# A change to a kernel

A Trainium2 kernel in raw Bass. Each change is traced through the code before it is run; then its result is given, and at the end why.

## The inputs

From the reference program:

~~~python
D_MODEL = 2048
BATCH = 1
SEQ = 256
DEPTH = 1
CHUNK = 64
NORM_EPS = 1e-6
ATT_HEADS = 16
ATT_KV_HEADS = 4
ATT_HEAD_DIM = 64
ATT_GROUP = ATT_HEADS // ATT_KV_HEADS
ATT_WIDTH = ATT_HEADS * ATT_HEAD_DIM
ATT_KV_WIDTH = ATT_KV_HEADS * ATT_HEAD_DIM
WINDOW = 128
WINDOW_CHUNKS = WINDOW // CHUNK
ROPE_THETA = 10000.0
RWKV_HEADS = 16
RWKV_HEAD_DIM = 64
RWKV_WIDTH = RWKV_HEADS * RWKV_HEAD_DIM
DECAY_LORA = 96
AAA_LORA = 96
GATE_LORA = 256
LN_X_EPS = 64e-5
RWKV_SHIFT_WIDTH = 3 * RWKV_WIDTH + DECAY_LORA + AAA_LORA + GATE_LORA
ATT_IN_WIDTH = ATT_WIDTH + 2 * ATT_KV_WIDTH
GATE_WIDTH = 2 * D_MODEL
IN_WIDTH = ATT_IN_WIDTH + RWKV_SHIFT_WIDTH + GATE_WIDTH
MEM_LEN = 256
X_HEADS = 4
X_HEAD_DIM = 128
X_WIDTH = X_HEADS * X_HEAD_DIM
FFN_HIDDEN = -(-8 * D_MODEL // (3 * 256)) * 256
kernel_name = 'chunk_causal_hybrid_swa_rwkv7_block'
~~~

The reference program's inputs, by name, type and shape:

~~~text
x: float32 [1, 256, 2048]
mem: float32 [1, 256, 2048]
positions: int32 [1, 256]
norm_mix: float32 [1, 2048]
w_in: float32 [1, 2048, 9152]
att_q_norm: float32 [1, 64]
att_k_norm: float32 [1, 64]
att_sinks: float32 [1, 16]
w_att_o: float32 [1, 1024, 2048]
rwkv_mu: float32 [1, 3520]
rwkv_w0: float32 [1, 1024]
rwkv_w2: float32 [1, 96, 1024]
rwkv_a0: float32 [1, 1024]
rwkv_a2: float32 [1, 96, 1024]
rwkv_g2: float32 [1, 256, 1024]
rwkv_k_k: float32 [1, 1024]
rwkv_k_a: float32 [1, 1024]
rwkv_r_k: float32 [1, 16, 64]
rwkv_lnx_w: float32 [1, 1024]
rwkv_lnx_b: float32 [1, 1024]
w_rwkv_o: float32 [1, 1024, 2048]
w_mix_out: float32 [1, 2048, 2048]
norm_cross: float32 [1, 2048]
norm_mem: float32 [1, 2048]
w_xq: float32 [1, 2048, 512]
w_xkv: float32 [1, 2048, 1024]
x_q_norm: float32 [1, 128]
x_k_norm: float32 [1, 128]
w_xo: float32 [1, 512, 2048]
norm_ffn: float32 [1, 2048]
w_ffn_in: float32 [1, 2048, 11264]
w_ffn_out: float32 [1, 5632, 2048]
~~~

## The kernel

This version passes the check below. Parts that the changes do not touch are left out, as marked.

~~~python
import numpy as np
import concourse.bass as bass
from concourse import mybir
from contextlib import ExitStack
F = mybir.dt.float32
R = mybir.dt.float32r
U8 = mybir.dt.uint8
I32 = mybir.dt.int32
ALU = mybir.AluOpType
ACT = mybir.ActivationFunctionType
AX = mybir.AxisListType.X
P = 128
S = 256
TT = S // P
D = 2048
KD = D // P
NC = 512
KW = 2
CH = 64
NCH = S // CH
HD = 64
AH, AKV = 16, 4
AW, AKW = AH * HD, AKV * HD
RW = 1024
DL, AL, GL = 96, 96, 256
SHIFT = 3 * RW + DL + AL + GL
LW = DL + AL + GL
ATT_IN = AW + 2 * AKW
PAIRS = RW // P
XH, XD = 4, 128
FH = 5632
KF = FH // P
EPS = 1e-6
LN_EPS = 64e-5
DECAY = float(np.exp(-0.5))
LEVELS = 6
RING = 4
LEAD = 3
PROJ = {}
# ... lines 40 to 46 left out
TILES = _t
C_ID, C_STRICT, C_INCL, C_ONES, C_STACK, C_FREQ, C_RESET = 0, 128, 256, 384, 512, 576, 608
C_N = C_RESET + S
T_MU, T_W0, T_A0, T_KK, T_KA, T_RK, T_LNW, T_LNB = 0, 24, 32, 40, 48, 56, 64, 72
T_MIX, T_CROSS, T_MEM, T_FFN, T_XQ, T_XK, T_MUL = 80, 96, 112, 128, 144, 145, 146
TWO_PI = 2 * np.pi
def two_pi_parts():
    rest, parts = TWO_PI, []
    for _ in range(3):
        m, e = np.frexp(rest)
        part = float(np.ldexp(np.floor(m * 256), int(e) - 8))
        parts.append(part)
        rest -= part
    return parts + [float(np.float32(rest))]
class Own:
    def __init__(self, eng, sem):
        self.eng, self.sem, self.base, self.n, self.start = eng, sem, 0, 0, 0
    def link(self, ins):
        ins.then_inc(self.sem, 1)
        self.n += 1
        self.eng.wait_ge(self.sem, self.base + self.n)
    def enter(self, i, per):
        self.start, self.per = self.base + self.n, per
        self.base, self.n = i * per + self.start, 0
    def leave(self, ins, i, trips):
        assert self.per > self.n
        ins.then_inc(self.sem, self.per - self.n)
        self.eng.wait_ge(self.sem, self.start + self.per + i * self.per)
        self.base, self.n = self.start + trips * self.per, 0
def block_kernel(nc, a, out):
    ctx = ExitStack()
    with ctx:
        def sb(name, shape, dt=F, stack=ctx):
            return stack.enter_context(nc.sbuf_tensor(name, shape, dt))
        def sem(name):
            return ctx.enter_context(nc.semaphore(name))
        pn_dram = nc.dram_tensor("rkv_scratch", [S, 3 * RW], F, kind="Internal").ap()
        raw = sb("raw", [P, RING, KW, NC])
        whi = sb("whi", [P, RING, KW, NC], R)
        wlo = sb("wlo", [P, RING, KW, NC], R)
        ahi = sb("ahi", [P, KD, S], R)
        alo = sb("alo", [P, KD, S], R)
        cst = sb("cst", [P, C_N])
        lvl = sb("lvl", [P, 2 * LEVELS, P], U8)
        tab = sb("tab", [P, 2, P])
        small = sb("small", [P, 64])
        tabf = tab[:, :, :].rearrange("p a b -> p (a b)")
        ident = cst[:, C_ID:C_ID + P]
        ones_bd = cst[:, C_ONES:C_ONES + P]
        mid = ExitStack()
        yhi = sb("yhi", [P, 8, S], R, mid)
        ylo = sb("ylo", [P, 8, S], R, mid)
        st = ExitStack()
        gates = sb("gates", [P, TT, 2 * D], F, st)
        s0 = ExitStack()
        x0 = sb("x0", [P, TT, D], F, s0)
        xn0 = sb("xn0", [P, TT, D], F, s0)
        rows = sb("rows", [P, 2, P], F, s0)
        s0.close()
        s1 = ExitStack()
        txw = sb("txw", [DL, S], F, s1)
        txa = sb("txa", [AL, S], F, s1)
        txg = sb("txg", [P, 2, S], F, s1)
        w2b = sb("w2b", [DL, P], F, s1)
        a2b = sb("a2b", [AL, P], F, s1)
        g2b = sb("g2b", [P, 2, P], F, s1)
        s2 = ExitStack()
        stage = sb("stage", [P, 2, TT, NC], F, s2)
        lor = sb("lor", [P, TT, LW], F, s2)
        lT = sb("lT", [P, 4, S + 1], F, s2)
        ldif = sb("ldif", [P, 4, S], F, s2)
        s2.close()
        s3 = ExitStack()
        prm = sb("prm", [P, 10], F, s3)
        blk = sb("blk", [P, TT, 3, P], F, s3)
        dif = sb("dif", [P, 3, S], F, s3)
        pT = sb("pT", [P, 3, S + 1], F, s3)
        rkv = sb("rkv", [P, 3, S], F, s3)
        vecs = {n: sb("v_" + n, [P, S], F, s3) for n in
                ("sw", "a", "g", "kraw", "sq", "L", "Lx", "pinc", "pinv", "pexc", "nrm", "kk", "b", "k2")}
        bd = {n: sb("bd_" + n, [P, NCH, P], F, s3) for n in ("a", "b", "k", "r", "v")}
        mabT = sb("mabT", [P, NCH, P], F, s3)
        makT = sb("makT", [P, NCH, P], F, s3)
        nrkT = sb("nrkT", [P, NCH, P], F, s3)
        nrbT = sb("nrbT", [P, NCH, P], F, s3)
        bn = sb("bn", [P, NCH, P], F, s3)
        kn = sb("kn", [P, NCH, P], F, s3)
        vst = sb("vst", [P, NCH, HD], F, s3)
        inv = sb("inv", [P, NCH, P], F, s3)
        invT = sb("invT", [P, NCH, P], F, s3)
        xs = sb("xs", [P, NCH, P], F, s3)
        wu = sb("wu", [P, 2, HD], F, s3)
        state = sb("state", [P, HD], F, s3)
        sdec = sb("sdec", [P, HD], F, s3)
        yc = sb("yc", [P, NCH, HD], F, s3)
        ln = sb("ln", [P, 4, NCH], F, s3)
        s3.close()
        s1.close()
        s4 = ExitStack()
        ohi = sb("ohi", [P, 8, S], R, s4)
        olo = sb("olo", [P, 8, S], R, s4)
        s5 = ExitStack()
        qkv = sb("qkv", [P, TT, ATT_IN], F, s5)
        qT = sb("qT", [HD, AH + AKV, S], F, s5)
        vev = sb("vev", [P, 2, AKW], F, s5)
# ... lines 152 to 161 left out
        r2 = sb("r2", [P, AW + AKW], F, s6)
        hs = sb("hs", [P, AH + AKV], F, s6)
        s6.close()
        s7 = ExitStack()
        sc = [sb(f"sc{t}", [P, 4, P], F, s7) for t in range(TT)]
        pr = sb("pr", [P, 4, P], F, s7)
        prT = sb("prT", [P, 4, P], F, s7)
        sm = sb("sm", [P, 4, 4], F, s7)
        s7.close()
        s5.close()
        s4.close()
        st.close()
        s9 = ExitStack()
        h = sb("h", [P, TT, D], F, s9)
        s10 = ExitStack()
        xn = sb("xn", [P, TT, D], F, s10)
        memn = sb("memn", [P, TT, D], F, s10)
        kvn = sb("kvn", [P, TT, 2 * NC], F, s10)
        xqn = sb("xqn", [P, TT, NC], F, s10)
        xtmp = sb("xtmp", [P, NC], F, s10)
        kxT = sb("kxT", [P, XH, S], F, s10)
        qxT = sb("qxT", [P, XH, S], F, s10)
        sx = sb("sx", [P, XH, S], F, s10)
        pxT = sb("pxT", [P, XH, TT, P], F, s10)
        xst = sb("xst", [P, 8, XH], F, s10)
        s10.close()
        s9.close()
        mid.close()
        s11 = ExitStack()
        fsg = sb("fsg", [P, TT, NC], F, s11)
        fact = sb("fact", [P, TT, NC], F, s11)
        fout = sb("fout", [P, TT, NC], F, s11)
        sb("ffn_gap", [P, TT, NC], F, s11)
        sb("residual_place", [P, TT, D], F, s11)
        fhi = sb("fhi", [P, KF, S], R, s11)
        s12 = ExitStack()
        xf = sb("xf", [P, TT, D], F, s12)
        s12.close()
        flo = sb("flo", [P, KF, S], R, s11)
        s11.close()
        pj = [[ctx.enter_context(nc.psum_tensor(f"pj{b}{t}", [P, NC], F)) for t in range(TT)] for b in range(2)]
        mb = [ctx.enter_context(nc.psum_tensor(f"mb{b}", [P, NC], F)) for b in range(4)]
        raw_full = [sem(f"raw_full{n}") for n in range(RING)]
        hi_ready, lo_ready = sem("hi_ready"), sem("lo_ready")
        w_used = sem("w_used")
        proj_evac = sem("proj_evac")
        const_in, rows_zero, rows_in, x_in = sem("const_in"), sem("rows_zero"), sem("rows_in"), sem("x_in")
        rows_T, tab_ready = sem("rows_T"), sem("tab_ready")
        sumsq, ms_ready, root_ready, xn_ready = sem("sumsq"), sem("ms_ready"), sem("root_ready"), sem("xn_ready")
        tr_done, act_hi, act_lo = sem("tr_done"), sem("act_hi"), sem("act_lo")
        dve_step, act_step, pool_step = sem("dve_step"), sem("act_step"), sem("pool_step")
        lor_T, lor_mixed, lor_act = sem("lor_T"), sem("lor_mixed"), sem("lor_act")
        stage_free = [sem(f"stage_free{b}") for b in range(2)]
        zeros_ready = sem("zeros_ready")
        blk_in, prm_ready, pair_done, lor_used = sem("blk_in"), sem("prm_ready"), sem("pair_done"), sem("lor_used")
        pair_T, pair_lor, lor_sig, k_sq, k_ss, ss_ready, norm_ready = [sem(n) for n in (
            "pair_T", "pair_lor", "lor_sig", "k_sq", "k_ss", "ss_ready", "norm_ready")]
        logs_ready, decays_ready, rk_ready, bonus_ready, bd_ready = [sem(n) for n in (
            "logs_ready", "decays_ready", "rk_ready", "bonus_ready", "bd_ready")]
        products, masked_T, inv_init, masked, flips, flips_out = [sem(n) for n in (
            "products", "masked_T", "inv_init", "masked", "flips", "flips_out")]
        x_done, x_out, y_done, inv_next = sem("x_done"), sem("x_out"), sem("y_done"), sem("inv_next")
        w_done, w_out, u_done, u_out, s_done, s_out, yp_done = [sem(n) for n in (
            "w_done", "w_out", "u_done", "u_out", "s_done", "s_out", "yp_done")]
        var_ready, std_ready, yn_ready, yT_done, y_ready, y_hi = [sem(n) for n in (
            "var_ready", "std_ready", "yn_ready", "yT_done", "y_ready", "y_hi")]
        att_in, trig_arg, trig_ready = sem("att_in"), sem("trig_arg"), sem("trig_ready")
        hs_ready, hr_ready, roped, q_T, q_out, v_even = [sem(n) for n in (
            "hs_ready", "hr_ready", "roped", "q_T", "q_out", "v_even")]
        scores, shifted, exped, probs, probs_T, probs_out, o_done, o_hi, o_lo = [sem(n) for n in (
            "scores", "shifted", "exped", "probs", "probs_T", "probs_out", "o_done", "o_hi", "o_lo")]
        h_in, mem_in = sem("h_in"), sem("mem_in")
        xh_arg, xh_root, xh_ready, xT_done, xT_out = [sem(n) for n in (
            "xh_arg", "xh_root", "xh_ready", "xT_done", "xT_out")]
        xs_done, xs_shift, xs_exp, xs_prob, xp_T, xp_out, xo_done, xo_hi, xo_lo = [sem(n) for n in (
            "xs_done", "xs_shift", "xs_exp", "xs_prob", "xp_T", "xp_out", "xo_done", "xo_hi", "xo_lo")]
        o_stored = sem("o_stored")
        block = ctx.enter_context(nc.Block())
        def t_val(n, i=0, per=0):
            return 16 * (n // RING + 1) + i * (16 * per // RING)
        @block.sync
        def _(sp):
            def load(ap, r0, c0, width, n, i=0, per=0):
                if n >= RING:
                    sp.wait_ge(lo_ready, n + 1 - RING + i * per)
                src = ap[r0:r0 + KW * P, :].rearrange("(k p) n -> p k n", p=P)
                src = src[:, :, c0] if isinstance(c0, slice) else src[:, :, bass.ds(c0, width)]
                sp.dma_start(raw[:, n % RING, :, 0:width], src).then_inc(raw_full[n % RING], 16)
            def straight(name, ap, c0, chunks, width=NC):
                base, _, per = PROJ[name]
                for c in range(chunks):
                    for t in range(per):
                        load(ap, t * KW * P, slice(c0 + c * NC, c0 + c * NC + width), width, base + c * per + t)
            def looped(name, ap, c0, chunks, body=1):
                base, _, per = PROJ[name]
                with sp.Fori(0, chunks // body) as i:
                    for c in range(body):
                        for t in range(per):
                            load(ap, t * KW * P, i * (body * NC) + (c0 + c * NC), NC, base + c * per + t,
                                 i, body * per)
            w_in = a["w_in"][0]
            straight("lora", w_in, ATT_IN + 3 * RW, 1, LW)
            looped("rkv", w_in, ATT_IN, 6)
            looped("gates", w_in, ATT_IN + SHIFT, PAIRS)
            looped("qkv", w_in, 0, 3)
            looped("rwkv_o", a["w_rwkv_o"][0], 0, 4)
            looped("att_o", a["w_att_o"][0], 0, 4)
            looped("mix", a["w_mix_out"][0], 0, 4)
            looped("xkv", a["w_xkv"][0], 0, 2)
            straight("xq", a["w_xq"][0], 0, 1)
            straight("xo", a["w_xo"][0], 0, 4)
            base, _, per = PROJ["ffn_in"]
            with sp.Fori(0, FH // NC) as i:
                for c in range(2):
                    for t in range(per):
                        load(a["w_ffn_in"][0], t * KW * P, i * NC + c * FH, NC, base + c * per + t, i, 2 * per)
            looped("ffn_out", a["w_ffn_out"][0], 0, 4, body=2)
            out_v = out[0].rearrange("(t p) d -> p t d", p=P)
            for c in range(4):
                sp.wait_ge(proj_evac, PROJ["ffn_out"][1] + c + 1)
                sp.dma_start(out_v[:, :, c * NC:(c + 1) * NC], h[:, :, c * NC:(c + 1) * NC]).then_inc(o_stored, 16)
            sp.wait_ge(o_stored, 16 * 4)
        @block.gpsimd
        def _(pool):
            own = Own(pool, pool_step)
            x_v = a["x"][0].rearrange("(t p) d -> p t d", p=P)
            pool.memset(rows[:, 1, :], 0.0).then_inc(rows_zero, 1)
            for t in range(TT):
                pool.dma_start(x0[:, t, :], x_v[:, t, :]).then_inc(x_in, 16)
            pool.dma_start(cst[:, :], a["constants"]).then_inc(const_in, 16)
            pool.dma_start(lvl[:, :, :], a["level_masks"]).then_inc(const_in, 16)
            mu = a["rwkv_mu"][0]
            vectors = [(T_MU, mu[0:3 * RW]), (T_W0, a["rwkv_w0"][0]), (T_A0, a["rwkv_a0"][0]),
                       (T_KK, a["rwkv_k_k"][0]), (T_KA, a["rwkv_k_a"][0]),
                       (T_RK, a["rwkv_r_k"][0].rearrange("h d -> (h d)")),
                       (T_LNW, a["rwkv_lnx_w"][0]), (T_LNB, a["rwkv_lnx_b"][0]),
                       (T_MIX, a["norm_mix"][0]), (T_CROSS, a["norm_cross"][0]), (T_MEM, a["norm_mem"][0]),
                       (T_FFN, a["norm_ffn"][0]), (T_XQ, a["x_q_norm"][0]), (T_XK, a["x_k_norm"][0]),
                       (T_MUL + 2, mu[3 * RW + DL + AL:SHIFT])]
            pool.wait_ge(rows_zero, 1)
            for r, v in vectors:
                n = v.shape[0] // P
                pool.dma_start(rows[r % P:r % P + n, r // P, :], v.rearrange("(n q) -> n q", q=P)).then_inc(rows_in, 16)
            for k in range(2):
                pool.dma_start(rows[T_MUL % P + k:T_MUL % P + k + 1, 1, 0:DL],
                               mu[3 * RW + k * DL:3 * RW + (k + 1) * DL].rearrange("(n q) -> n q", n=1))\
                    .then_inc(stage_free[k], 16)
            with pool.Fori(0, 3) as i:
                for b in range(2):
                    pool.wait_ge(proj_evac, PROJ["rkv"][1] + b + 1 + 2 * i)
                    dst = pn_dram.rearrange("(t p) n -> p t n", p=P)
                    pool.dma_start(dst[:, :, bass.ds(i * (2 * NC) + b * NC, NC)], stage[:, b, :, :])\
                        .then_inc(stage_free[b], 16)
            for b in range(2):
                pool.wait_ge(stage_free[b], 16 * 4)
            for n in ("a", "b", "k", "r", "v"):
                own.link(pool.memset(bd[n][:, :, :], 0.0))
            pool.memset(pT[:, :, 0:1], 0.0).then_inc(zeros_ready, 1)
            pool.wait_ge(lor_act, 1)
            with pool.Fori(0, PAIRS) as i:
                pool.wait_ge(pair_done, i + 1)
                src = pn_dram.rearrange("(t p) (m n) -> p t m n", p=P, m=3)
                for t in range(TT):
                    pool.dma_start(blk[:, t, :, :], src[:, t, :, bass.ds(i * P, P)]).then_inc(blk_in, 16)
                pool.dma_start(w2b[:, :], a["rwkv_w2"][0][:, bass.ds(i * P, P)]).then_inc(blk_in, 16)
                pool.dma_start(a2b[:, :], a["rwkv_a2"][0][:, bass.ds(i * P, P)]).then_inc(blk_in, 16)
                pool.dma_start(g2b[:, :, :], a["rwkv_g2"][0].rearrange("(k p) n -> p k n", p=P)[:, :, bass.ds(i * P, P)])\
                    .then_inc(blk_in, 16)
                pool.tensor_copy(prm[:, :], tab[:, 0, 0:80].rearrange("q (m b) -> q m b", b=8)[:, :, bass.ds(i, 1)]
                                 .rearrange("q m b -> q (m b)")).then_inc(prm_ready, 1)
            pool.wait_ge(pair_done, PAIRS + 1)
            pool.dma_start(posi[:, :], a["positions"][0].rearrange("(t p) -> p t", p=P),
                           allow_slow_non_contiguous=True).then_inc(att_in, 16)
            pool.dma_start(gq[:, 0, :], a["att_q_norm"][0:1, :].broadcast_to([P, HD])).then_inc(att_in, 16)
            pool.dma_start(gq[:, 1, :], a["att_k_norm"][0:1, :].broadcast_to([P, HD])).then_inc(att_in, 16)
            pool.dma_start(sink[:, :], a["att_sinks"][0:1, :].broadcast_to([P, AH])).then_inc(att_in, 16)
            pool.wait_ge(act_lo, 16)
            pool.dma_start(h[:, :, :], x_v).then_inc(h_in, 16)
            pool.dma_start(memn[:, :, :], a["mem"][0].rearrange("(t p) d -> p t d", p=P)).then_inc(mem_in, 16)
        @block.tensor
        def _(pe):
            mm, tr = nc.tensor.matmul, nc.tensor.transpose
            def chunk_units(hi, lo, name, c, width=NC, bank=None, i=0, body=0):
                base, first, per = PROJ[name]
                dst = pj[(first + c) % 2 if bank is None else bank]
                for t in range(per):
                    n = base + c * per + t
                    pe.wait_ge(lo_ready, n + 1 + i * (body * per))
                    for k in range(KW):
                        for tt in range(TT):
                            kt = KW * t + k
                            ah, al = (op[:, kt, tt * P:(tt + 1) * P] for op in (hi, lo))
                            wh, wl = (op[:, n % RING, k, 0:width] for op in (whi, wlo))
                            o = dst[tt][:, 0:width]
                            mm(o, ah, wh, start=kt == 0, stop=False)
                            mm(o, ah, wl, start=False, stop=False)
                            last = mm(o, al, wh, start=False, stop=kt == KW * per - 1)
                            if k == KW - 1 and tt == TT - 1:
                                last.then_inc(w_used, 1)
                            yield
            def chunk(hi, lo, name, c, width=NC, i=0, body=0):
                _, first, _ = PROJ[name]
                if first + c >= 2:
                    pe.wait_ge(proj_evac, first + c - 1 + i * body)
                for _ in chunk_units(hi, lo, name, c, width, None, i, body):
                    pass
            def transposes(q, src, width=D, k0=0, fixed=None, i=0, per=0):
                if q >= 4:
                    pe.wait_ge(act_lo, (q - 3 if fixed is None else q - fixed) + i * per)
                dst = mb[q % 4 if fixed is None else fixed]
                for k in range(2):
                    for t in range(TT):
                        last = tr(dst[:, k * S + t * P:k * S + (t + 1) * P],
                                  src[:, t, (k0 + k) * P:(k0 + k + 1) * P], ident)
                last.then_inc(tr_done, 1)
            pe.wait_ge(const_in, 32)
            pe.wait_ge(rows_in, 16 * 15)
            for b in range(2):
                pe.wait_ge(stage_free[b], 16)
            for k in range(2):
                last = tr(mb[3][:, k * P:(k + 1) * P], rows[:, k, :], ident)
            last.then_inc(rows_T, 1)
            pe.wait_ge(tab_ready, 1)
            pe.wait_ge(xn_ready, TT)
            for q in range(8):
                transposes(q, xn0, k0=2 * q)
            pe.wait_ge(act_lo, 8)
            chunk(ahi, alo, "lora", 0, LW)
            pe.wait_ge(proj_evac, 1)
            for k, (c0, w) in enumerate(((0, DL), (DL, AL), (DL + AL, P), (DL + AL + P, P))):
                for t in range(TT):
                    last = tr(mb[k // 2][0:w, (k % 2) * S + t * P:(k % 2) * S + (t + 1) * P], lor[:, t, c0:c0 + w], ident)
            last.then_inc(lor_T, 1)
            with pe.Fori(0, 3) as i:
                for c in range(2):
                    chunk(ahi, alo, "rkv", c, i=i, body=2)
            pe.wait_ge(lor_act, 1)
            with pe.Fori(0, PAIRS) as i:
                pe.wait_ge(proj_evac, PROJ["gates"][1] + i)
                units = chunk_units(ahi, alo, "gates", 0, bank=0, i=i, body=1)
                def fill(n):
                    for _ in range(n):
                        next(units)
                def per_chunk(dst, lhs, rhs):
                    for c in range(NCH):
                        last = mm(dst[:, c * P:(c + 1) * P], lhs[:, c, :], rhs[:, c, :], start=True, stop=True)
                    return last
                fill(2)
                pe.wait_ge(blk_in, i * 80 + 80)
                for m in range(3):
                    for t in range(TT):
                        last = tr(mb[m // 2][:, (m % 2) * S + t * P:(m % 2) * S + (t + 1) * P], blk[:, t, m, :], ident)
                last.then_inc(pair_T, 1)
                mm(mb[2][:, 0:S], w2b[:, :], txw[:, :], start=True, stop=True)
                mm(mb[2][:, S:2 * S], a2b[:, :], txa[:, :], start=True, stop=True)
                for k in range(2):
                    last = mm(mb[3][:, 0:S], g2b[:, k, :], txg[:, k, :], start=k == 0, stop=k == 1)
                last.then_inc(pair_lor, 1)
                fill(3)
                pe.wait_ge(k_sq, i + 1)
                mm(pj[1][1][:, 0:S], ones_bd, vecs["sq"][:, :], start=True, stop=True).then_inc(k_ss, 1)
                fill(2)
# ... lines 424 to 443 left out
                pe.wait_ge(masked, i * 5 + 4)
                for l in range(1, LEVELS):
                    if l > 1:
                        pe.wait_ge(inv_next, i * (LEVELS - 1) + (l - 1))
                    per_chunk(mb[3], mabT, inv).then_inc(x_done, 1)
                    fill(1)
                    if l == 1:
                        pe.wait_ge(flips_out, i + 1)
                    pe.wait_ge(x_out, i * (LEVELS - 1) + l)
                    if l < LEVELS - 1:
                        per_chunk(mb[0], invT, xs)
                    per_chunk(mb[1], xs, invT).then_inc(y_done, 1)
                    fill(1)
                pe.wait_ge(inv_next, i * (LEVELS - 1) + (LEVELS - 1))
                pe.wait_ge(masked, i * 5 + 5)
                for c in range(NCH):
# ... lines 460 to 599 left out
        def _(act):
            own = Own(act, act_step)
            go = nc.scalar.activation
            def split(name, c, k, width=NC, i=0, body=0):
                base, _, per = PROJ[name]
                n = base + c * per + LEAD + k
                if n >= TILES:
                    return
                act.wait_ge(raw_full[n % RING], t_val(n, i, body * per))
                if n >= RING:
                    act.wait_ge(w_used, n + 1 - RING + i * (body * per))
                w = LW if PROJ["lora"][0] <= n < PROJ["rkv"][0] else NC
                go(whi[:, n % RING, :, 0:w], raw[:, n % RING, :, 0:w], ACT.Copy).then_inc(hi_ready, 1)
            def splits(name, c, i=0, body=0, k0=0, k1=None):
                for k in range(k0, PROJ[name][2] if k1 is None else k1):
                    split(name, c, k, i=i, body=body)
            def chunk_done(name, c, i=0, body=0):
                base, _, per = PROJ[name]
                act.wait_ge(w_used, base + (c + 1) * per + i * (body * per))
                return pj[(PROJ[name][1] + c) % 2]
            def squares(src, junk, n, ready):
                for t in range(TT):
                    ready(t)
                    go(junk[:, t, :], src[:, t, :], ACT.Square, accum_out=small[:, 2 * n + t:2 * n + t + 1]).then_inc(sumsq, 1)
            def root(n):
                act.wait_ge(ms_ready, n + 1)
                go(small[:, 16 + 2 * n:18 + 2 * n], small[:, 8 + 2 * n:10 + 2 * n], ACT.Sqrt).then_inc(root_ready, 1)
            def hi_part(q, gain, dst=None, kt0=0, fixed=None, i=0, per=0):
                act.wait_ge(tr_done, q + 1 + i * per)
                src = mb[q % 4 if fixed is None else fixed]
                if gain is None:
                    go(dst, src[:, :].rearrange("p (k t) -> p k t", k=2), ACT.Copy).then_inc(act_hi, 1)
                else:
                    for k in range(2):
                        last = go(ahi[:, kt0 + k, :], src[:, k * S:(k + 1) * S], ACT.Copy,
                                  scale=tabf[:, gain + kt0 + k:gain + kt0 + k + 1])
                    last.then_inc(act_hi, 1)
            for n in range(LEAD):
                act.wait_ge(raw_full[n], t_val(n))
                w = LW if PROJ["lora"][0] == 0 else NC
                go(whi[:, n, :, 0:w], raw[:, n, :, 0:w], ACT.Copy).then_inc(hi_ready, 1)
            squares(x0, xn0, 0, lambda t: act.wait_ge(x_in, 16 * TT))
            root(0)
            act.wait_ge(tab_ready, 1)
# ... lines 644 to 661 left out
            with act.Fori(0, PAIRS) as i:
                def sp(k):
                    split("gates", 0, k, i=i, body=1)
                v = vecs
                col = lambda k: prm[:, k:k + 1]
                sp(0)
                act.wait_ge(prm_ready, i + 1)
# ... lines 669 to 689 left out
                last.then_inc(flips_out, 1)
                for l in range(1, LEVELS):
                    act.wait_ge(x_done, i * (LEVELS - 1) + l)
                    go(xs[:, :, :], mb[3][:, :].rearrange("p (c t) -> p c t", c=NCH), ACT.Copy).then_inc(x_out, 1)
                    if l in (2, 4):
# ... lines 695 to 748 left out
            def mem_ready(t):
                act.wait_ge(mem_in, 16)
# ... lines 751 to 760 left out
            def hidden_ready(t):
                act.wait_ge(proj_evac, PROJ["mix"][1] + 4)
                act.wait_ge(tr_done, 24)
# ... lines 764 to 792 left out
            def out_ready(t):
                act.wait_ge(proj_evac, PROJ["xo"][1] + 4)
# ... lines 795 to 798 left out
            def gate(c, i=0, body=0):
                splits("ffn_in", c, i=i, body=body)
                banks = chunk_done("ffn_in", c, i, body)
                act.wait_ge(proj_evac, PROJ["ffn_in"][1] + c + i * body)
                for t in range(TT):
                    last = go(fsg[:, t, :], banks[t][:, :], ACT.Silu)
                last.then_inc(proj_evac, 1)
# ... lines 806 to 817 left out
        def _(dve):
# ... lines 819 to 821 left out
            MUL, ADD, SUB, MAX = ALU.mult, ALU.add, ALU.subtract, ALU.max
            def split(name, c, k, i=0, body=0):
                base, _, per = PROJ[name]
                n = base + c * per + LEAD + k
                if n >= TILES:
                    return
                dve.wait_ge(hi_ready, n + 1 + i * (body * per))
                if n >= RING:
                    dve.wait_ge(w_used, n + 1 - RING + i * (body * per))
                w = LW if PROJ["lora"][0] <= n < PROJ["rkv"][0] else NC
                s = n % RING
                v_.tensor_tensor(wlo[:, s, :, 0:w], raw[:, s, :, 0:w], whi[:, s, :, 0:w].bitcast(F), SUB).then_inc(lo_ready, 1)
            def splits(name, c, i=0, body=0):
                for k in range(PROJ[name][2]):
                    split(name, c, k, i, body)
            def chunk_done(name, c, i=0, body=0):
                base, _, per = PROJ[name]
                dve.wait_ge(w_used, base + (c + 1) * per + i * (body * per))
                return pj[(PROJ[name][1] + c) % 2]
            def normalise(src, dst, n):
                dve.wait_ge(sumsq, TT * (n + 1))
                v_.tensor_scalar(small[:, 8 + 2 * n:10 + 2 * n], small[:, 2 * n:2 * n + 2], 1.0 / D, EPS, MUL, ADD)\
                    .then_inc(ms_ready, 1)
                dve.wait_ge(root_ready, n + 1)
                link(v_.reciprocal(small[:, 24 + 2 * n:26 + 2 * n], small[:, 16 + 2 * n:18 + 2 * n]))
                for t in range(TT):
                    v_.tensor_scalar(dst[:, t, :], src[:, t, :], small[:, 24 + 2 * n + t:25 + 2 * n + t], None, MUL)\
                        .then_inc(xn_ready, 1)
            def lo_part(q, gain, hi=None, lo=None, kt0=0, fixed=None, i=0, per=0):
                dve.wait_ge(act_hi, q + 1 + i * per)
                src = mb[q % 4 if fixed is None else fixed]
                if gain is None:
                    v_.tensor_tensor(lo, src[:, :].rearrange("p (k t) -> p k t", k=2), hi.bitcast(F), SUB).then_inc(act_lo, 1)
                else:
                    for k in range(2):
                        g = gain + kt0 + k
                        last = v_.scalar_tensor_tensor(alo[:, kt0 + k, :], src[:, k * S:(k + 1) * S], tabf[:, g:g + 1],
                                                       ahi[:, kt0 + k, :].bitcast(F), MUL, SUB)
                    last.then_inc(act_lo, 1)
# ... lines 861 to 885 left out
            dve.wait_ge(zeros_ready, 1)
            with dve.Fori(0, PAIRS) as i:
                own.enter(i, 96)
                def sp(k):
                    split("gates", 0, k, i, 1)
                v = {n: t[:, :] for n, t in vecs.items()}
                col = lambda k: prm[:, k:k + 1]
                halves = (slice(0, HD), slice(HD, P))
                per = lambda ap: ap.rearrange("p (c t) -> p c t", c=NCH)
                bc = lambda ap: ap.unsqueeze(1).broadcast_to([P, NCH, P])
                sp(0)
                dve.wait_ge(prm_ready, i + 1)
                dve.wait_ge(pair_T, i + 1)
                v_.tensor_copy(pT[:, 0:2, 1:S + 1], mb[0][:, :].rearrange("p (k t) -> p k t", k=2))
                link(v_.tensor_copy(pT[:, 2, 1:S + 1], mb[1][:, 0:S]))
                link(v_.tensor_tensor(dif[:, :, :], pT[:, :, 0:S], pT[:, :, 1:S + 1], SUB))
                for m in (0, 2, 1):
                    last = v_.scalar_tensor_tensor(rkv[:, m, :], dif[:, m, :], col(m), pT[:, m, 1:S + 1], MUL, ADD)
                link(last)
                r_, k_, vv = (rkv[:, m, :] for m in range(3))
                link(v_.tensor_scalar(v["kraw"], k_, col(5), None, MUL))
                v_.tensor_tensor(v["sq"], v["kraw"], v["kraw"], MUL).then_inc(k_sq, 1)
                dve.wait_ge(lor_sig, i + 1)
                link(v_.tensor_tensor_scan(v["L"], cst[:, C_RESET:C_RESET + S], v["sw"], 0.0, MUL, ADD))
                v_.tensor_tensor(v["Lx"], v["L"], v["sw"], SUB).then_inc(logs_ready, 1)
                sp(1)
                dve.wait_ge(k_ss, i + 1)
                v_.tensor_scalar(v["nrm"], pj[1][1][:, 0:S], 1e-24, None, MAX).then_inc(ss_ready, 1)
                link(v_.tensor_scalar(v["b"], v["a"], -1.0, col(6), ADD, MUL))
                link(v_.scalar_tensor_tensor(v["k2"], v["b"], 1.0, k_, ADD, MUL))
                v_.scalar_tensor_tensor(v["sq"], r_, col(7), v["k2"], MUL, MUL).then_inc(rk_ready, 1)
                dve.wait_ge(norm_ready, i + 1)
                link(v_.reciprocal(v["nrm"], v["nrm"]))
                link(v_.tensor_tensor(v["kk"], v["kraw"], v["nrm"], MUL))
                link(v_.tensor_tensor(v["b"], v["kk"], v["a"], MUL))
                dve.wait_ge(decays_ready, i + 1)
                for e, q in enumerate(halves):
                    put = lambda n: bd[n][q, :, e * HD:(e + 1) * HD]
                    v_.scalar_tensor_tensor(put("a"), per(v["kk"][q]), -1.0, per(v["pexc"][q]), MUL, MUL)
                    v_.tensor_tensor(put("b"), per(v["b"][q]), per(v["pinv"][q]), MUL)
                    v_.tensor_tensor(put("k"), per(v["k2"][q]), per(v["pinv"][q]), MUL)
                    v_.tensor_tensor(put("r"), per(r_[q]), per(v["pinc"][q]), MUL)
                    last = v_.tensor_copy(put("v"), per(vv[q]))
                last.then_inc(bd_ready, 1)
                sp(2)
                dve.wait_ge(inv_init, i + 1)
                dve.wait_ge(products, i * 5 + 1)
                flat = lambda t: t[:, :].rearrange("p (c t) -> p c t", c=NCH)
                v_.copy_predicated(invT[:, :, :], bc(lvl[:, LEVELS, :]), flat(mb[0]))
                v_.tensor_tensor(mabT[:, :, :], flat(mb[0]), bc(cst[:, C_STRICT:C_STRICT + P]), MUL).then_inc(masked, 1)
                dve.wait_ge(products, i * 5 + 2)
                v_.copy_predicated(inv[:, :, :], bc(lvl[:, 0, :]), flat(mb[1])).then_inc(masked, 1)
                for n, (dst, src, mask) in enumerate(((makT, mb[2], C_STRICT), (nrkT, mb[3], C_INCL), (nrbT, pj[1][0], C_INCL))):
                    dve.wait_ge(products, i * 5 + 3 + n)
                    v_.tensor_tensor(dst[:, :, :], flat(src), bc(cst[:, mask:mask + P]), MUL).then_inc(masked, 1)
                for l in range(1, LEVELS):
                    if l in (3, 5):
                        sp(3 if l == 3 else 4)
                    dve.wait_ge(y_done, i * (LEVELS - 1) + l)
                    if l < LEVELS - 1:
                        v_.copy_predicated(inv[:, :, :], bc(lvl[:, l, :]), flat(mb[0]))
                    v_.copy_predicated(invT[:, :, :], bc(lvl[:, LEVELS + l, :]), flat(mb[1])).then_inc(inv_next, 1)
                sp(5)
                for c in range(NCH):
                    dve.wait_ge(w_done, i * NCH + (c + 1))
                    v_.tensor_copy(wu[:, 0, :], mb[2][:, 0:HD]).then_inc(w_out, 1)
                    if c in (1, 2):
                        sp(5 + c)
                    if c < NCH - 1:
                        end = v["pinc"][:, c * CH + CH - 1:c * CH + CH]
                        if c:
                            link(v_.tensor_scalar(sdec[:, :], state[:, :], end, None, MUL))
                        dve.wait_ge(s_done, i * 3 + (c + 1))
                        if c:
                            dve.wait_ge(yp_done, i * NCH + (c + 1))
                            v_.scalar_tensor_tensor(state[:, :], mb[3][:, 0:HD], end, sdec[:, :], MUL, ADD).then_inc(s_out, 1)
                        else:
                            v_.tensor_scalar(state[:, :], mb[3][:, 0:HD], end, None, MUL).then_inc(s_out, 1)
                dve.wait_ge(yp_done, i * NCH + NCH)
                y = pj[1][0][:, 0:NCH * HD].rearrange("p (c n) -> p c n", c=NCH)
                wide = lambda k: ln[:, k, :].unsqueeze(2).broadcast_to([P, NCH, HD])
                link(v_.reduce_sum(ln[:, 0, :], y, AX))
                link(v_.tensor_scalar(ln[:, 1, :], ln[:, 0, :], 1.0 / HD, None, MUL))
                link(v_.tensor_tensor(yc[:, :, :], y, wide(1), SUB))
                link(v_.tensor_tensor(per(v["kraw"]), yc[:, :, :], yc[:, :, :], MUL))
                link(v_.reduce_sum(ln[:, 2, :], per(v["kraw"]), AX))
                v_.tensor_scalar(ln[:, 2, :], ln[:, 2, :], 1.0 / HD, LN_EPS, MUL, ADD).then_inc(var_ready, 1)
                dve.wait_ge(std_ready, i + 1)
                link(v_.reciprocal(ln[:, 3, :], ln[:, 3, :]))
                for e, q in enumerate(halves):
                    last = v_.tensor_tensor(bd["v"][q, :, e * HD:(e + 1) * HD], yc[q, :, :],
                                            ln[q, 3, :].unsqueeze(2).broadcast_to([HD, NCH, HD]), MUL)
                last.then_inc(yn_ready, 1)
                dve.wait_ge(bonus_ready, i + 1)
                link(v_.tensor_tensor(v["kk"], pj[1][1][:, S:2 * S], vv, MUL))
                dve.wait_ge(yT_done, i + 1)
                link(v_.tensor_scalar(v["b"], mb[0][:, 0:S], col(8), col(9), MUL, ADD))
                own.leave(v_.tensor_tensor(v["b"], v["b"], v["kk"], ADD), i, PAIRS)
                v_.tensor_tensor(v["Lx"], v["b"], v["g"], MUL).then_inc(y_ready, 1)
                dve.wait_ge(y_hi, i + 1)
                v_.tensor_tensor(ylo[:, bass.ds(i, 1), :], v["Lx"].unsqueeze(1), yhi[:, bass.ds(i, 1), :].bitcast(F), SUB)\
                    .then_inc(pair_done, 1)
            with dve.Fori(0, 3) as i:
                splits("qkv", 0, i, 1)
            def gated(name, c, i, first):
                banks = chunk_done(name, c, i, 2)
                for t in range(TT):
                    col0 = i * (2 * NC) + (c * NC + (D if first else 0))
                    g = gates[:, t, bass.ds(col0, NC)]
                    ins = v_.tensor_tensor(g, banks[t][:, :], g, MUL)
                    if first:
                        last = ins
                    else:
                        link(ins)
                        last = v_.tensor_tensor(g, g, gates[:, t, bass.ds(i * (2 * NC) + (c * NC + D), NC)], ADD)
                last.then_inc(proj_evac, 1)
# ... lines 1002 to 1014 left out
            for f in range(2):
                prev = ang[:, :, :]
                for part in two_pi_parts():
                    link(v_.scalar_tensor_tensor(red[:, f, :, :], turns[:, f, :, :], -part, prev, MUL, ADD))
                    prev = red[:, f, :, :]
            link(v_.tensor_scalar(red[:, 0, :, :], red[:, 0, :, :], float(np.pi / 2), None, ADD))
            v_.tensor_scalar(red[:, :, :, :], red[:, :, :, :], 3.1415925, -3.1415925, ALU.min, MAX).then_inc(trig_arg, 1)
            link(v_.tensor_scalar(sink[:, :], sink[:, :], float(HD) ** 0.5, None, MUL))
# ... lines 1023 to 1054 left out
            for g in range(AKV):
                for t in range(TT):
# ... lines 1057 to 1067 left out
                    link(last)
                    wide = lambda k: sm[:, k, :].unsqueeze(2).broadcast_to([P, 4, P])
                    link(v_.reduce_max(sm[:, 0, :], sc[t][:, :, :], AX))
                    link(v_.tensor_tensor(sm[:, 0, :], sm[:, 0, :], sink[:, 4 * g:4 * g + 4], MAX))
# ... lines 1072 to 1093 left out
            def residual(name, c, i=0, body=0):
                banks = chunk_done(name, c, i, body)
                for t in range(TT):
                    cols = bass.ds(i * (2 * NC) + c * NC, NC) if body else slice(c * NC, (c + 1) * NC)
                    last = v_.tensor_tensor(h[:, t, cols], banks[t][:, :], h[:, t, cols], ADD)
                last.then_inc(proj_evac, 1)
# ... lines 1100 to 1137 left out
                link(v_.reciprocal(xst[:, 2, :], xst[:, 1, :]))
                v_.tensor_tensor(sx[:, :, :], sx[:, :, :], xst[:, 2, :].unsqueeze(2).broadcast_to([P, XH, S]), MUL)\
                    .then_inc(xs_prob, 1)
                dve.wait_ge(xo_hi, t + 1)
                at = slice(t * P, (t + 1) * P)
                v_.tensor_tensor(ylo[:, 0:XH, at], mb[0][:, :].rearrange("p (j t) -> p j t", j=XH),
                                 yhi[:, 0:XH, at].bitcast(F), SUB).then_inc(xo_lo, 1)
            for c in range(4):
                splits("xo", c)
                residual("xo", c)
            normalise(h, xf, 3)
            for q in range(8):
                lo_part(32 + q, T_FFN, kt0=2 * q)
            def up(c, i=0, body=0):
                splits("ffn_in", c, i, body)
                banks = chunk_done("ffn_in", c, i, body)
                dve.wait_ge(proj_evac, PROJ["ffn_in"][1] + c + i * body)
                for t in range(TT):
                    last = v_.tensor_tensor(fact[:, t, :], banks[t][:, :], fsg[:, t, :], MUL)
                last.then_inc(proj_evac, 1)
            splits("ffn_in", 0)
            up(1)
            with dve.Fori(0, FH // NC - 1) as i:
                splits("ffn_in", 2, i, 2)
                for j in range(2):
                    at = bass.ds(i * 4 + 2 * j, 2)
                    lo_part(40 + j, None, fhi[:, at, :], flo[:, at, :], fixed=j, i=i, per=2)
                up(3, i, 2)
            for j in range(2):
                at = slice(KF - 4 + 2 * j, KF - 2 + 2 * j)
                lo_part(38 + 2 * (FH // NC) + j, None, fhi[:, at, :], flo[:, at, :], fixed=j)
            for c in range(4):
                splits("ffn_out", c)
                residual("ffn_out", c)
def constants():
    i = np.arange(P)
    same = (i[:, None] // HD) == (i[None, :] // HD)
    table = np.zeros((P, C_N), np.float32)
    table[:, C_ID:C_ID + P] = np.eye(P)
    table[:, C_STRICT:C_STRICT + P] = same & (i[:, None] < i[None, :])
    table[:, C_INCL:C_INCL + P] = same & (i[:, None] <= i[None, :])
    table[:, C_ONES:C_ONES + P] = same
    table[:, C_STACK:C_STACK + HD] = (i[:, None] % HD) == np.arange(HD)[None, :]
    half = HD // 2
    table[:, C_FREQ:C_FREQ + half] = np.float32(10000.0) ** (-np.arange(half, dtype=np.float32) / np.float32(half))
    table[:, C_RESET:C_RESET + S] = (np.arange(S) % CH) != 0
    masks = np.zeros((P, 2 * LEVELS, P), np.uint8)
    for l in range(LEVELS):
        b = 1 << l
        m = (i[:, None] // b == i[None, :] // b + 1) & (i[:, None] // b % 2 == 1)
        masks[:, l, :] = m
        masks[:, LEVELS + l, :] = m.T
    return table, masks
NAMES = ("x", "mem", "positions", "norm_mix", "w_in", "att_q_norm", "att_k_norm", "att_sinks", "w_att_o", "rwkv_mu",
         "rwkv_w0", "rwkv_w2", "rwkv_a0", "rwkv_a2", "rwkv_g2", "rwkv_k_k", "rwkv_k_a", "rwkv_r_k", "rwkv_lnx_w",
         "rwkv_lnx_b", "w_rwkv_o", "w_mix_out", "norm_cross", "norm_mem", "w_xq", "w_xkv", "x_q_norm", "x_k_norm",
         "w_xo", "norm_ffn", "w_ffn_in", "w_ffn_out")
def kernel(**inputs):
    import concourse.bacc as bacc
    from concourse.bass_utils import run_bass_kernel_spmd
    nc = bacc.Bacc("TRN2", target_bir_lowering=False, num_devices=1)
    arrays = {n: np.ascontiguousarray(inputs[n]) for n in NAMES}
    arrays["constants"], arrays["level_masks"] = constants()
    aps = {n: nc.dram_tensor(f"in_{n}", v.shape, mybir.dt.from_np(v.dtype), kind="ExternalInput").ap()
           for n, v in arrays.items()}
    out = nc.dram_tensor("out_dram", (1, S, D), F, kind="ExternalOutput").ap()
    block_kernel(nc, aps, out)
    r = run_bass_kernel_spmd(nc, [{f"in_{n}": v for n, v in arrays.items()}], core_ids=[0])
    return r.results[0]["out_dram"]
~~~

## The check

Each version is built for the chip and then run in the instruction-level simulator with its race detector on. The run must end, and the outputs must be finite and agree with the reference within bounds. A version can fail by a data race, a semaphore race, a deadlock, NaN or inf, wrong values, a read of memory that it has not written, or a refusal by the build. The simulator fills memory that was never written with NaN and refuses most reads of bytes that still belong to an earlier tile.

## Change 1, to the kernel above

~~~diff
--- before.py
+++ after.py
@@ -102,6 +102,7 @@
         x0 = sb("x0", [P, TT, D], F, s0)
         xn0 = sb("xn0", [P, TT, D], F, s0)
         rows = sb("rows", [P, 2, P], F, s0)
+        lvlf = sb("lvlf", [P, 2 * LEVELS, P], F, s0)
         s0.close()
         s1 = ExitStack()
         txw = sb("txw", [DL, S], F, s1)
@@ -205,6 +206,7 @@
         hi_ready, lo_ready = sem("hi_ready"), sem("lo_ready")
         w_used = sem("w_used")
         proj_evac = sem("proj_evac")
+        masks_in, masks_ready = sem("masks_in"), sem("masks_ready")
         const_in, rows_zero, rows_in, x_in = sem("const_in"), sem("rows_zero"), sem("rows_in"), sem("x_in")
         rows_T, tab_ready = sem("rows_T"), sem("tab_ready")
         sumsq, ms_ready, root_ready, xn_ready = sem("sumsq"), sem("ms_ready"), sem("root_ready"), sem("xn_ready")
@@ -220,6 +222,7 @@
             "logs_ready", "decays_ready", "rk_ready", "bonus_ready", "bd_ready")]
         products, masked_T, inv_init, masked, flips, flips_out = [sem(n) for n in (
             "products", "masked_T", "inv_init", "masked", "flips", "flips_out")]
+        waited = sem("waited")
         x_done, x_out, y_done, inv_next = sem("x_done"), sem("x_out"), sem("y_done"), sem("inv_next")
         w_done, w_out, u_done, u_out, s_done, s_out, yp_done = [sem(n) for n in (
             "w_done", "w_out", "u_done", "u_out", "s_done", "s_out", "yp_done")]
@@ -289,7 +292,7 @@
             for t in range(TT):
                 pool.dma_start(x0[:, t, :], x_v[:, t, :]).then_inc(x_in, 16)
             pool.dma_start(cst[:, :], a["constants"]).then_inc(const_in, 16)
-            pool.dma_start(lvl[:, :, :], a["level_masks"]).then_inc(const_in, 16)
+            pool.dma_start(lvlf[:, :, :], a["level_masks"]).then_inc(masks_in, 16)
             mu = a["rwkv_mu"][0]
             vectors = [(T_MU, mu[0:3 * RW]), (T_W0, a["rwkv_w0"][0]), (T_A0, a["rwkv_a0"][0]),
                        (T_KK, a["rwkv_k_k"][0]), (T_KA, a["rwkv_k_a"][0]),
@@ -306,6 +309,8 @@
                 pool.dma_start(rows[T_MUL % P + k:T_MUL % P + k + 1, 1, 0:DL],
                                mu[3 * RW + k * DL:3 * RW + (k + 1) * DL].rearrange("(n q) -> n q", n=1))\
                     .then_inc(stage_free[k], 16)
+            pool.wait_ge(masks_in, 16)
+            pool.tensor_copy(lvl[:, :, :], lvlf[:, :, :]).then_inc(masks_ready, 1)
             with pool.Fori(0, 3) as i:
                 for b in range(2):
                     pool.wait_ge(proj_evac, PROJ["rkv"][1] + b + 1 + 2 * i)
@@ -374,7 +379,7 @@
                         last = tr(dst[:, k * S + t * P:k * S + (t + 1) * P],
                                   src[:, t, (k0 + k) * P:(k0 + k + 1) * P], ident)
                 last.then_inc(tr_done, 1)
-            pe.wait_ge(const_in, 32)
+            pe.wait_ge(const_in, 16)
             pe.wait_ge(rows_in, 16 * 15)
             for b in range(2):
                 pe.wait_ge(stage_free[b], 16)
@@ -929,11 +934,14 @@
                 last.then_inc(bd_ready, 1)
                 sp(2)
                 dve.wait_ge(inv_init, i + 1)
+                flat = lambda t: t[:, :].rearrange("p (c t) -> p c t", c=NCH)
                 dve.wait_ge(products, i * 5 + 1)
-                flat = lambda t: t[:, :].rearrange("p (c t) -> p c t", c=NCH)
+                dve.sem_inc(waited, 1)
+                dve.wait_ge(masks_ready, 1)
                 v_.copy_predicated(invT[:, :, :], bc(lvl[:, LEVELS, :]), flat(mb[0]))
                 v_.tensor_tensor(mabT[:, :, :], flat(mb[0]), bc(cst[:, C_STRICT:C_STRICT + P]), MUL).then_inc(masked, 1)
                 dve.wait_ge(products, i * 5 + 2)
+                dve.sem_inc(waited, 1)
                 v_.copy_predicated(inv[:, :, :], bc(lvl[:, 0, :]), flat(mb[1])).then_inc(masked, 1)
                 for n, (dst, src, mask) in enumerate(((makT, mb[2], C_STRICT), (nrkT, mb[3], C_INCL), (nrbT, pj[1][0], C_INCL))):
                     dve.wait_ge(products, i * 5 + 3 + n)
@@ -942,6 +950,7 @@
                     if l in (3, 5):
                         sp(3 if l == 3 else 4)
                     dve.wait_ge(y_done, i * (LEVELS - 1) + l)
+                    dve.sem_inc(waited, 1)
                     if l < LEVELS - 1:
                         v_.copy_predicated(inv[:, :, :], bc(lvl[:, l, :]), flat(mb[0]))
                     v_.copy_predicated(invT[:, :, :], bc(lvl[:, LEVELS + l, :]), flat(mb[1])).then_inc(inv_next, 1)
@@ -1181,7 +1190,7 @@
     half = HD // 2
     table[:, C_FREQ:C_FREQ + half] = np.float32(10000.0) ** (-np.arange(half, dtype=np.float32) / np.float32(half))
     table[:, C_RESET:C_RESET + S] = (np.arange(S) % CH) != 0
-    masks = np.zeros((P, 2 * LEVELS, P), np.uint8)
+    masks = np.zeros((P, 2 * LEVELS, P), np.float32)
     for l in range(LEVELS):
         b = 1 << l
         m = (i[:, None] // b == i[None, :] // b + 1) & (i[:, None] // b % 2 == 1)
~~~

### Trace

1. The hunks, in order.
- New SBUF tensor `lvlf`, `[P, 12, P]` fp32, in stack `s0` after `rows`.
- New semaphores `masks_in` and `masks_ready`.
- New semaphore `waited`.
- Pool: the mask DMA now writes `lvlf` and increments `masks_in`; `const_in` loses one increment of 16.
- Pool: `wait_ge(masks_in, 16)`, then `tensor_copy(lvl, lvlf)` fp32 to uint8, incrementing `masks_ready`.
- PE: the `const_in` wait drops from 32 to 16.
- DVE pair loop: `flat` moves up; `sem_inc(waited, 1)` follows the waits on `products` and `y_done`; `wait_ge(masks_ready, 1)` precedes the first `copy_predicated`.
- `constants()`: masks become float32.

2. The `const_in` count. Producers after the change: only `pool.dma_start(cst[:, :], a["constants"]).then_inc(const_in, 16)`, so the total is 16. PE waits for 16, the full count of one DMA, which the Trainium skill page "DMA: Bandwidth & Descriptors" says means all its data has landed. Does another engine still wait for 32? No printed ACT or DVE line waits on `const_in`. The DVE prologue, lines 861 to 885, is left out. On the printed lines the count is consistent.

3. The DMA and the cast. The DRAM tensor takes `mybir.dt.from_np(v.dtype)`, now fp32, and `lvlf` is fp32 with shape (128, 12, 128) on both sides, so no cast occurs in the DMA. The Pool copy has both operands in SBUF, legal for GpSimd. Values 0.0 and 1.0 become uint8 0 and 1, the same masks as before. `pool.wait_ge(masks_in, 16)` orders the read of `lvlf` after its DMA. Closed.

4. The write of `lvl` against its readers. The printed readers are the DVE `copy_predicated` lines. Trip 0 waits `masks_ready >= 1` before `bc(lvl[:, LEVELS, :])` is read; the later reads of `lvl[:, 0, :]`, `lvl[:, l, :]` follow on the same queue. For trips 1 to 7 the semaphore stays at 1 and the wait passes. One increment, one value: no ambiguity. `lvl` lives in `ctx` and shares bytes with nothing.

5. The `waited` increments. Per trip 1 + 1 + 5 = 7, over 8 trips 56. No line waits on `waited`, so no wait can be met by the wrong increment. These are sequencer instructions with no memory operand. The neighbouring waits still block the sequencer before the `copy_predicated` issues, so the read of `mb[0]` after `products` and `y_done` stays ordered. `own.enter(i, 96)` uses `dve_step` and is untouched. Three more semaphores: roughly 95 in all, below the 256 on the core, of which some are reserved.

6. Where `lvlf` lies. Stacks close and their bytes are reused by the next tensors. Offsets per partition, counted from the end of `gates`:
- `s0`: `x0` 0 to 16384, `xn0` 16384 to 32768, `rows` 32768 to 33792, `lvlf` 33792 to 39936 (12 × 128 × 4 = 6144).
- `s1`: `txw` 0 to 1024, `txa` to 2048, `txg` to 4096, `w2b` to 4608, `a2b` to 5120, `g2b` to 6144.
- `s2`: `stage` 6144 to 14336, `lor` (2 × 448 × 4 = 3584) to 17920, `lT` (4 × 257 × 4 = 4112) to 22032, `ldif` to 26128.
`s2` ends below 33792, so no `s2` tensor touches `lvlf`.

7. The `s3` tensors from 6144. `prm` 40, `blk` 3072 (to 9256), `dif` 3072 (to 12328), `pT` 3084 (to 15412), `rkv` 3072 (to 18484). The 14 `vecs` take 14336 (to 32820). Then `bd_a` 32820 to 34868, `bd_b` to 36916, `bd_k` to 38964, `bd_r` to 41012. Alignment padding shifts these by tens of bytes. So `lvlf` overlaps the tail of `bd_a`, all of `bd_b` and `bd_k`, and the head of `bd_r`. Space is no concern: `s3` reaches far past 39936, so the peak does not grow.

8. First writers of those `bd` bytes. They are the Pool memsets: `for n in ("a", "b", "k", "r", "v"): own.link(pool.memset(bd[n][:, :, :], 0.0))`. Question: is the Pool read of `lvlf` by `tensor_copy` complete before `memset(bd["a"])` overwrites bytes 33792 to 34868? The copy increments only `masks_ready`, and Pool never waits on `masks_ready`. `own.link` waits after each memset, not before the first. Queue order alone may not close it: the Trainium skill page "GPSIMD Engine Reference" states that consecutive Pool instructions are not a barrier between cores. An order can still come through another engine.

9. Searching for that chain. Between the copy and the memsets Pool waits on `proj_evac` (values `PROJ["rkv"][1] + 1` up to `+ 6`) and on `stage_free[b] >= 64`. `stage_free[b]` gets 16 from the `rows` DMA and 3 × 16 from Pool's own `stage` stores, 64 in all; those DMAs touch `rows` and `stage`, and their completion says nothing about the compute copy. `proj_evac` comes from ACT or DVE after PE chunks. PE's waits before that are `const_in`, `rows_in`, `stage_free`, `tab_ready`, `xn_ready`, `act_lo`, `lo_ready`; none derives from `masks_ready`. The only wait on `masks_ready` in the diff is inside the DVE pair loop, behind `dve.wait_ge(zeros_ready, 1)`, and `zeros_ready` is incremented after the memsets. That wait comes too late to help.

10. Comparison with `rows`, which `bd_a` also covers (32820 to 33792). Its reader is the PE transpose, followed by `rows_T`, `tab_ready`, the `rkv` chunks and `proj_evac`, which Pool waits on. That reuse has a semaphore chain. The read of `lvlf` has none.

11. How firm is the gap? In time the copy finishes long before the memsets, and each core covers its own 16 partitions in both instructions, so the values would come out right. For the detector the question is a write after a read on one engine with no semaphore between them. Whether it treats that as ordered, the Trainium skill does not say. The kernel's own code points one way: it links even the five memsets of disjoint tensors, and waits `rows_zero` on the same engine. Some unlinked same-engine overwrites exist on DVE, such as `v["sq"]`, but there `k_sq` and `k_ss` order them through PE.

12. The DMA write of `lvlf` against the memsets. `pool.wait_ge(masks_in, 16)` stands before them on the Pool queue, so this pair is ordered. The later DVE writes into `bd` follow `masks_ready` only from trip 1; on trip 0 `put("b")` precedes that wait and rests on `zeros_ready`, which a Pool memset after the copy increments.

13. Weighing. Counts, dtypes, mask values and space hold. No deadlock appears on the printed lines, and `waited` has no waiter. The one open pair is Pool's `tensor_copy` reading `lvlf` and Pool's `memset(bd["a"])` writing the same bytes, with no semaphore from the copy's completion to the memset on any schedule. The forecast is a data race reported at the first `bd` memset; the version passes only if the detector accepts Pool queue order for a write after a read.

Verdict before the run: it fails with a data race (chance of passing: 40 in 100).

### Result

The version failed with a data race.

~~~text
RaceCondition: Single-core race (core 0)
WRITE(bd_a) without proper synchronization with prior op READ(lvlf) which is Pool instruction #27, but this WRITE is only synchronized with Pool instructions through #5.
Prior Instruction I-1080 :  PL TensorCopy wait:S[masks_in]>=16 out=[dt.uint8@lvl_set:[[1536, 128], [1, 1536]]] in=[dt.float32@lvlf_set:[[1536, 128], [1, 1536]]]  update:S[masks_ready]++1
Current Instruction I-1108 :  PL Memset wait:S[stage_free1]>=64 out=[dt.float32@bd_a_set:[[512, 128], [1, 512]]] mode=Const constant=0  update:S[pool_step]++1
~~~

## Trying a fix

Step 8 found it: Pool #27, the `TensorCopy` waiting `masks_in` >= 16, reads `lvlf`; the `Memset` waiting `stage_free1` >= 64 overwrites those bytes as `bd_a`, synchronized with Pool only through #5. The repair must wait for `masks_ready` before the first memset.

~~~diff
--- before.py
+++ after.py
@@ -320,4 +320,5 @@
             for b in range(2):
                 pool.wait_ge(stage_free[b], 16 * 4)
+            pool.wait_ge(masks_ready, 1)
             for n in ("a", "b", "k", "r", "v"):
                 own.link(pool.memset(bd[n][:, :, :], 0.0))
~~~

The copy increments `masks_ready` on completion, and the new wait precedes all five memsets, so the reuse of the `lvlf` bytes by `bd_a` to `bd_r` is ordered; DVE writes inherit that order through `zeros_ready`. The count stays 1, its producer stands earlier on the Pool queue, so no deadlock follows, and no space is added. The remaining risk is a later fault in the pair loop, around `waited` or in a left-out line still waiting for 32 on `const_in`. Chance of passing: 88 in 100.

The patched version passed the check.

The pass confirms that the one added wait gives the missing order, and no second fault showed; the patched version was not run on a chip. The patch cures the reported race and takes back no part of the change. The five memsets give up only a possible overlap with the mask copy. The wait need not stand exactly there: any place on the Pool queue between the copy and the first memset gives the same order. The `waited` increments passed along with the rest and were not tested alone.

## Why change 1 failed

The deciding rule comes from the message: between two compute instructions on Pool a write after a read needs a wait that carries the read's completion or an explicit drain, and queue order is not accepted for it. Before the change `rows` was the only `s0` tensor that reached the `bd` bytes, and its printed reader is PE, so no Pool read stood over them.

Likely only the checker objects: both operands start at partition 0, so each core meets only its own 16 partitions, and the Trainium skill page "GPSIMD Engine Reference" says that a core starts the next instruction after finishing its share.

The trace in hindsight. Steps 8 and 9 decided it, on the overlap found in steps 6 and 7. The offsets of `lvlf` and `bd_a` recount correctly.

One count is off: step 5 says "roughly 95 in all"; the printed `sem` calls give 107, still below the 256 on the core, of which some are reserved. Step 9's list of PE waits omits `proj_evac`, which PE waits on after the `lora` chunk and in `chunk`; on the printed lines it does not descend from `masks_ready` either, so the conclusion stands.

The result settles step 11's doubt. Step 12's DVE writes rest on `zeros_ready`, which in the patched version also follows the new wait. Steps 2, 9 and 10 rested partly on left-out lines (other `const_in` waits, producers of `proj_evac` and `tab_ready`); the message bears out step 9, and the pass of the patched version agrees with steps 2 and 10.

To carry over. When a change adds a staging tensor to a stack that closes early, compute which later tensors take its bytes, and check that each first writer of them is ordered, by its own wait, by an explicit drain between two compute instructions of one engine, or through a chain of semaphores, after the completion of every access to the staging tensor there, also when both run on Pool.
